# A change to a kernel

A Trainium2 kernel in raw Bass. Each change is traced through the code before it is run; then its result is given, and at the end why.

## The inputs

From the reference program:

~~~python
D_MODEL = 1024
BATCH = 1
SEQ = 256
DEPTH = 2
MIX_W = 512
N_BRANCH = 4
POOL_WINDOWS = (2, 4, 8, 16)
POOL_GROUPS = 4
POOL_GW = MIX_W // POOL_GROUPS
ATT_HEADS = 8
ATT_KV_HEADS = 2
HEAD_DIM = 64
ROPE_DIM = HEAD_DIM // 4
ROPE_THETA = 500000.0
IDX_HEADS = 8
IDX_DIM = 32
IDX_ROPE_DIM = IDX_DIM // 4
TOPK_MAX = 256
Q_BLOCK = 128
CONV_KERNEL = 31
SSM_HEADS = 8
SSM_HEAD_DIM = 64
SSM_GROUPS = 2
SSM_STATE = 64
SSM_CONV = 4
SSM_XBC = MIX_W + 2 * SSM_GROUPS * SSM_STATE
SSM_CHUNK = 128
D_FF = 2816
N_EXPERTS = 8
TOP_K = 2
D_FF_EXPERT = 3584
N_DENSE = (DEPTH + 1) // 2
N_MOE = DEPTH // 2
NORM_EPS = 1e-6
SPLIT_SIZES = (MIX_W, ATT_HEADS * HEAD_DIM, 2 * ATT_KV_HEADS * HEAD_DIM, IDX_HEADS * IDX_DIM, IDX_DIM, IDX_HEADS,
               2 * MIX_W, MIX_W, SSM_XBC, SSM_HEADS, N_BRANCH * D_MODEL)
IN_W = sum(SPLIT_SIZES)
kernel_name = 'hybrid_pool_dsa_conformer_ssd_moe'
~~~

The reference program's inputs, by name, type and shape:

~~~text
x: float32 [1, 256, 1024]
norm_mix: float32 [2, 1024]
w_in: float32 [2, 1024, 7984]
pool_w: float32 [2, 4, 128, 128]
pool_scale: float32 [2, 512]
conv_dw: float32 [2, 31, 512]
conv_b: float32 [2, 512]
conv_ln_g: float32 [2, 512]
conv_ln_b: float32 [2, 512]
ssm_conv_w: float32 [2, 4, 768]
ssm_conv_b: float32 [2, 768]
ssm_dt_bias: float32 [2, 8]
ssm_a_log: float32 [2, 8]
ssm_d: float32 [2, 8]
ssm_norm: float32 [2, 512]
w_br: float32 [2, 4, 512, 1024]
w_out: float32 [2, 1024, 1024]
norm_ffn: float32 [2, 1024]
ffn_w_gate: float32 [1, 1024, 2816]
ffn_w_up: float32 [1, 1024, 2816]
ffn_w_down: float32 [1, 2816, 1024]
moe_router: float32 [1, 1024, 8]
moe_w_gate: float32 [1, 8, 1024, 3584]
moe_w_up: float32 [1, 8, 1024, 3584]
moe_w_down: float32 [1, 8, 3584, 1024]
final_norm: float32 [1024]
~~~

## The kernel

This version passes the check below. Parts that the changes do not touch are left out, as marked.

~~~python
import numpy as np
import concourse.bass as bass
from concourse import mybir
from contextlib import ExitStack
D = 1024
T = 256
NB = T // 128
KT = D // 128
MIX = 512
MG = MIX // 128
F_DENSE = 2816
F_EXP = 3584
# ... lines 13 to 40 left out
CHUNKS = [("a", 2, "A"), ("gt", 2, "A"), ("kiwi", 2, "A"), ("kvqi", 2, "A"), ("q", 2, "A"), ("pool", 2, "A"),
# ... lines 42 to 44 left out
          ("g1h0", 2, "A"), ("g1h1", 2, "A"), ("br1h0", 1, "D"), ("br1h1", 1, "D"),
# ... lines 46 to 60 left out
for _n, _w in (("ident", 128), ("tri", 128), ("ones", 128), ("strict", 128), ("rotq", 128), ("roti", 128),
# ... lines 62 to 70 left out
    PARAMS[_n] = (_c, _w)
    _c += _w
NPARAM = _c
A_P, A_YPAD, A_CACC, A_QK, A_IDX = 0, 2176, 3320, 4344, 5624
A_KI, A_V, A_UPAD, A_XBCP, A_XBC, A_Z, A_GATES = 6392, 6904, 7160, 8248, 9802, 11338, 12362
A_SCORE, A_MASK, A_MISC = 14410, 14794, 15178
A_END = 15178 + 400
A_RAW = 0
A_SG, A_HID = 3 * PANEL, 3 * PANEL + 1024
def build(nc, x_d, gains_d, consts_d, params_d, w_in, w_br, w_out, fg, fu, fd, mg, mu, md, out_d):
    f32, f32r, i32 = mybir.dt.float32, mybir.dt.float32r, mybir.dt.int32
    ALU, ACT, AX = mybir.AluOpType, mybir.ActivationFunctionType, mybir.AxisListType
    ctx = ExitStack()
    with ctx:
        def sb(name, shape, dt=f32):
            return ctx.enter_context(nc.sbuf_tensor(name, shape, dt))
        def sem(name):
            return ctx.enter_context(nc.semaphore(name))
        raw_ring = sb("raw_ring", [128, MRING * PANEL])
        hi_ring = sb("hi_ring", [128, HRING, PANEL], f32r)
        lo_ring = sb("lo_ring", [128, HRING, PANEL], f32r)
        x = sb("x", [128, NB, D])
        hT_hi = sb("hT_hi", [128, KT, T], f32r)
        hT_lo = sb("hT_lo", [128, KT, T], f32r)
        act_hi = sb("act_hi", [128, 2048], f32r)
        act_lo = sb("act_lo", [128, 2048], f32r)
        hid_hi = sb("hid_hi", [128, 2, STEP_F], f32r)
        hid_lo = sb("hid_lo", [128, 2, STEP_F], f32r)
        pick = sb("pick", [128, NB, 128], f32r)
        pickT = sb("pickT", [128, NB, 128], f32r)
        ident_r = sb("ident_r", [128, 128], f32r)
        rt_hi = sb("rt_hi", [128, 64], f32r)
        rt_lo = sb("rt_lo", [128, 64], f32r)
        consts = sb("consts", [128, NCONST])
        params = sb("params", [128, NPARAM])
        gain = sb("gain", [128, D])
        mrg = sb("mrg", [128, 2 * D])
        arena = sb("arena", [128, A_END])
        small = sb("small", [128, 64])
        meta = sb("meta", [1, 4], i32)
        pairs = [ctx.enter_context(nc.psum_tensor(f"pair{i}", [128, 1024], f32)) for i in range(2)]
        aux = ctx.enter_context(nc.psum_tensor("aux", [128, 2048], f32))
        def C(n):
            return consts[:, CONSTS[n][0]:CONSTS[n][0] + CONSTS[n][1]]
        def W(n, i=0, k=1):
            o = PARAMS[n][0]
            return params[:, o + i:o + i + k]
        def ar(o, n):
            return arena[:, o:o + n]
        def ar3(o, a, b):
            return arena[:, o:o + a * b].rearrange("p (a b) -> p a b", b=b)
        def raw(slot):
# ... lines 123 to 128 stand in the diff
        x_in, ident_in, const_in, param_in, gain_in, stored = sem("x_in"), sem("ident_in"), sem("const_in"), sem("param_in"), sem("gain_in"), sem("stored")
        hi_ready, lo_ready, panel_used = sem("hi_ready"), sem("lo_ready"), sem("panel_used")
        emptied = {"A": sem("emptied_by_act"), "D": sem("emptied_by_dve")}
        v_done, a_done = sem("v_done"), sem("a_done")
        names = ["squared", "meaned", "rooted", "normed", "turned", "hT_hi_done", "hT_lo_done",
                 "ki_turned", "ki_copied", "rotated", "roped", "k_swapped", "k_copied", "indexed", "relued", "scored",
                 "masked", "glued", "conved", "ln_summed", "centred", "ln_squared", "ln_varied", "ln_rooted",
                 "ln_scaled", "ln_sig", "pooled", "pool_mixed", "branch_f", "branch_hi", "branch_lo", "merged_done",
                 "merged_hi", "merged_lo", "logits_done", "logits_read", "negmax_done", "exped", "probs_done",
                 "probs_turned", "probs_copied", "attended", "att_copied", "xbc_sig", "xbc_done",
                 "dt_abs", "dt_exp", "dt_plus", "dt_ln", "dt_done", "a_exp", "xs_turned", "xd_done", "cb_done", "cbm_done",
                 "acol_done", "acol_read", "arow_done", "arow_read", "decay_exp", "mixm_done", "y_done", "y_read", "z_sig",
                 "gated", "rms_squared", "rms_summed", "rms_rooted", "merge_read", "out_read",
                 "gu_silu", "hid_done", "hid_hi_done", "hid_lo_done", "hid_turned", "down_done", "down_read",
                 "router_split", "routed_T", "routed_copied", "routed", "route_read", "route_exp", "masks_done", "counted", "tables_done", "pick_done",
                 "pick_turned", "pickT_done", "gathered", "hx_hi_done", "hx_lo_done", "oe_hi_done", "oe_lo_done",
                 "scattered", "x_added", "meta_done", "hN_hi_done", "hN_lo_done", "final_done", "ident_done", "pads_done",
                 "extra_done", "router_hi", "xbc_tap", "one_set", "z_done", "dense_added"]
        S = {n: sem(n) for n in names}
        block = ctx.enter_context(nc.Block())
        MIX_BASE = [0, MIX_PANELS + DENSE_PANELS]
        DENSE_BASE = MIX_PANELS
        EXP_BASE = MIX_BASE[1] + MIX_PANELS
        uses = [0] * FRING
        MSLOT = [[], []]
        DENSE_USE0, EXP_USE0 = None, None
        for L in range(2):
            for i in range(MIX_PANELS):
                s = i % MRING
                MSLOT[L].append((s, uses[s]))
                uses[s] += 1
            if L == 0:
                DENSE_USE0 = list(uses)
                for i in range(DENSE_PANELS):
                    uses[i % FRING] += 1
            else:
                EXP_USE0 = list(uses)
        MREADY = [{}, {}]
        last_user = {}
        def ev(L, name):
            who = CHUNKS[CH_INDEX[name]][2]
            n = sum(1 for c in CHUNKS[:CH_INDEX[name] + 1] if c[2] == who)
            return emptied[who], L * (N_EVA if who == "A" else N_EVD) + n
        def pair_of(name):
            return pairs[CH_INDEX[name] % 2]
        def used_after(L, name):
            return MIX_BASE[L] + CH_PANEL[name] + CHUNKS[CH_INDEX[name]][1]
        def pos_a(s):
            return 3 * s - 1 if not (isinstance(s, int) and s == 0) else 0
        def pos_d(s, n):
            return 3 * n - 1 if isinstance(s, int) and s == n - 1 else 3 * s + 4
        def ffn_span(n):
# ... lines 181 to 297 left out
        def _(act):
# ... lines 299 to 303 left out
            def to_hi(p, slot, use, cols, h=None):
# ... lines 305 to 307 left out
                nc.scalar.activation(hi_ring[:, h, 0:cols], raw(slot)[:, 0:cols], ACT.Copy).then_inc(hi_ready, 1)
# ... lines 309 to 324 left out
            def norm_hi(n):
                for j in range(4):
                    act.wait_ge(S["turned"], 4 * n + j + 1)
                    nc.scalar.activation(hT_hi[:, 2 * j:2 * j + 2, :].rearrange("p k t -> p (k t)"),
                                         aux[:, j * 512:(j + 1) * 512], ACT.Copy).then_inc(S["hT_hi_done"], 1)
            def mixer(L):
# ... lines 331 to 341 left out
                def evac(out, in_, func=ACT.Copy, scale=1.0, last=False):
# ... lines 343 to 352 left out
                if L == 0:
                    act.wait_ge(ident_in, 16)
                    nc.scalar.activation(ident_r[:, :], C("ident"), ACT.Copy).then_inc(S["ident_done"], 1)
                after("a")
                evac(ar(A_P, 1024), pair_of("a")[:, :], last=True)
                after("gt")
                evac(ar(A_P + 1024, 1024), pair_of("gt")[:, :], ACT.Sigmoid, last=True)
                after("kiwi")
                g = pair_of("kiwi")
                for b in range(NB):
                    evac(ar3(A_KI + b * 128, 4, 32), g[:, b * 40:b * 40 + 32].unsqueeze(1).broadcast_to([128, 4, 32]))
# ... lines 364 to 372 left out
                evac(ar3(A_UPAD, 4, PPAD + T)[:, :, PPAD:], pair_of("pool")[:, :].rearrange("p (g t) -> p g t", t=T), last=True)
                act.wait_ge(S["ki_turned"], L + 1)
                nc.scalar.activation(ar(A_IDX + 512, 256), aux[:, 0:256], ACT.Copy).then_inc(S["ki_copied"], 1)
                after("xbc0")
                evac(ar3(A_XBCP, 6, SPAD + T)[:, 0:4, SPAD:], pair_of("xbc0")[:, :].rearrange("p (g t) -> p g t", t=T), last=True)
                after("xbc1")
                g = pair_of("xbc1")
                evac(ar3(A_XBCP, 6, SPAD + T)[:, 4:6, SPAD:], g[:, 0:512].rearrange("p (g t) -> p g t", t=T))
# ... lines 381 to 385 left out
                    h = int(name[3])
                    evac(ar(A_GATES + h * 1024, 1024), pair_of(name)[:, :], ACT.Sigmoid, last=True)
                def branch_hi(i, src=A_UPAD):
                    nc.scalar.activation(act_hi[:, (i % 2) * 1024:(i % 2 + 1) * 1024], ar(src, 1024), ACT.Copy)\
                       .then_inc(S["branch_hi"], 1)
                def relu(b):
                    act.wait_ge(S["indexed"], 2 * L + b + 1)
                    if b == 0:
                        act.wait_ge(S["pooled"], L + 1)
                    else:
                        act.wait_ge(S["scored"], 2 * L + b)
                    w = 128 * (b + 1)
                    nc.scalar.activation(ar3(A_P, 8, w).rearrange("p (h j) w -> p j h w", j=4),
                                         aux[:, :].rearrange("p (j c) -> p j c", j=4)[:, :, 0:2 * w]
                                         .rearrange("p j (h w) -> p j h w", w=w), ACT.Relu).then_inc(S["relued"], 1)
                act.wait_ge(S["centred"], L + 1)
                nc.scalar.activation(ar(A_YPAD, 1024), ar(A_CACC, 1024), ACT.Square).then_inc(S["ln_squared"], 1)
                act.wait_ge(S["dt_abs"], L + 1)
                nc.scalar.activation(ar(A_MISC + 48, 16), ar(A_MISC + 48, 16), ACT.Exp, scale=-1.0).then_inc(S["dt_exp"], 1)
                nc.scalar.activation(ar(A_MISC + 112, 8), W("a_log", 0, 8), ACT.Exp).then_inc(S["a_exp"], 1)
                act.wait_ge(S["dt_plus"], L + 1)
                nc.scalar.activation(ar(A_MISC + 80, 16), ar(A_MISC + 64, 16), ACT.Ln).then_inc(S["dt_ln"], 1)
                after("z")
                evac(ar(A_Z, 1024), pair_of("z")[:, :], last=True)
                act.wait_ge(*ev(L, "lnvar"))
                nc.scalar.activation(ar(A_MISC + 128, T), ar(A_MISC + 128, T), ACT.Sqrt).then_inc(S["ln_rooted"], 1)
                hi_upto(CH_PANEL["g2h1"] + 1)
                act.wait_ge(S["ln_scaled"], L + 1)
                for g in range(MG):
                    ins = nc.scalar.activation(ar(A_YPAD + g * T, T), ar(A_CACC + g * T, T), ACT.Sigmoid,
                                               scale=W("ln_g", g), bias=W("ln_b", g))
                ins.then_inc(S["ln_sig"], 1)
                gate("g2h0")
                hi_upto(CH_PANEL["br2h1"])
                act.wait_ge(S["branch_f"], 2 * L + 1)
                branch_hi(0, A_CACC)
                act.wait_ge(S["k_swapped"], L + 1)
                nc.scalar.activation(ar(A_KI, 256), aux[:, 0:256], ACT.Copy).then_inc(S["k_copied"], 1)
                gate("g2h1")
                relu(0)
                act.wait_ge(S["pool_mixed"], L + 1)
                for g in range(MG):
                    ins = nc.scalar.activation(ar(A_UPAD + g * T, T), pair_of("pooly")[:, g * T:(g + 1) * T], ACT.Copy,
                                               scale=W("pool_scale", g))
                ins.then_inc(emptied["A"], 1)
                act.wait_ge(*ev(L, "pooly"))
                branch_hi(1)
                hi_upto(25)
                relu(1)
                hi_upto(26)
                def exps(u):
                    j, b = u % 4, u // 4
# ... lines 438 to 451 stand in the diff
                    nc.scalar.activation(ar(A_UPAD + j * T + b * 128, 128), aux[:, 1536 + j * 128:1664 + j * 128], ACT.Copy)\
                       .then_inc(S["att_copied"], 1)
                act.wait_ge(S["branch_lo"], 4 * L + 2)
                for u in range(8):
                    hi_upto(UNIT_PANEL + u + 2)
# ... lines 457 to 464 stand in the diff
                        gate("g0h1", "br2h1")
                    if u == 6:
                        gate("g1h0", "br0h0")
# ... lines 468 to 473 stand in the diff
                gate("g1h1", "br0h1")
                def decay(h):
                    act.wait_ge(S["arow_read"], 8 * L + h + 1)
                    e = A_YPAD + (h % 2) * 384
                    nc.scalar.activation(ar(e, 384), ar(e, 384), ACT.Exp).then_inc(S["decay_exp"], 1)
                for h in range(8):
                    if h % 2 == 0:
                        hi_upto(HEAD_PANEL + h // 2 + 3)
                    decay(h)
                gate("g3h0", "br1h0")
                hi_upto(CH_PANEL["br3h0"] + 1)
                act.wait_ge(S["gated"], L + 1)
                nc.scalar.activation(ar(A_P, 1024), ar(A_XBCP, 1024), ACT.Square).then_inc(S["rms_squared"], 1)
                act.wait_ge(*ev(L, "rmsum"))
                nc.scalar.activation(ar(A_MISC + 128, T), ar(A_MISC + 128, T), ACT.Sqrt).then_inc(S["rms_rooted"], 1)
                act.wait_ge(S["branch_f"], 2 * L + 2)
                branch_hi(3)
                gate("g3h1", "br1h1")
                hi_upto(CH_PANEL["out0"] + 1)
                for h in range(2):
                    hi_upto(CH_PANEL["out0"] + 2 + h)
                    act.wait_ge(*ev(L, f"br3h{h}"))
                    act.wait_ge(panel_used, used_after(L, f"br{BR_ORDER[2 + h]}h1"))
                    nc.scalar.activation(act_hi[:, h * 1024:(h + 1) * 1024], mrg[:, h * 1024:(h + 1) * 1024], ACT.Copy)\
                       .then_inc(S["merged_hi"], 1)
                hi_upto(MIX_PANELS)
            def ffn_stream(base, use0, n, silu, hid_hi_op, ahead=False, start=lambda: None, middle=lambda: None, last=lambda: None):
                def hi(c, i):
                    slot = c % FRING
                    to_hi(base + c + 6 * i, slot, use0(slot) + c // FRING + i, PANEL, (BASE_MOD[0] + c) % HRING)
                def step(s0, i):
                    silu(s0, i)
                    if s0 < n - 1:
                        hi(3 * s0 + 3, i)
                        if s0 == 1:
                            middle()
                        hid_hi_op(s0, i)
                        hi(3 * s0 + 4, i)
                        if s0 < n - 2:
                            hi(3 * s0 + 5, i)
                    else:
                        hi(3 * n - 1, i)
                        hid_hi_op(s0, i)
                        last()
                if not ahead:
                    hi(0, 0)
                    hi(1, 0)
                start()
                hi(2, 0)
                step(0, 0)
                step(1, 0)
                reps = ffn_span(n)
# ... lines 526 to 544 left out
            def dense_hid_hi(s0, i):
# ... lines 546 to 549 left out
                nc.scalar.activation(act_hi[:, o:o + 512], ar(A_HID + o, 512), ACT.Copy).then_inc(S["hid_hi_done"], 1)
# ... lines 551 to 554 left out
            nc.scalar.activation(rt_hi[:, :], W("router", 0, 64), ACT.Copy).then_inc(S["router_hi"], 1)
# ... lines 556 to 559 left out
            nc.scalar.activation(act_hi[:, :], mrg[:, :], ACT.Copy).then_inc(S["hN_hi_done"], 1)
            act.wait_ge(S["routed_T"], 1)
            nc.scalar.activation(arena[0:8, A_MISC:A_MISC + 256], aux[0:8, 1024:1280], ACT.Copy).then_inc(S["routed_copied"], 1)
            act.wait_ge(S["route_read"], 1)
            nc.scalar.activation(small[:, 12:14], small[:, 10:12], ACT.Exp).then_inc(S["route_exp"], 1)
            def hx_hi(j):
                act.wait_ge(S["gathered"], j + 1)
                nc.scalar.activation(hT_hi[:, 0:4, :].rearrange("p k t -> p (k t)"), aux[:, 1024:2048], ACT.Copy)\
                   .then_inc(S["hx_hi_done"], 1)
            def expert(j, first=False):
# ... lines 570 to 577 left out
                def hid_hi_op(s0, i):
# ... lines 579 to 581 left out
                    nc.scalar.activation(hid_hi[:, s0 % 2, :], pairs[s0 % 2][:, 512:512 + STEP_F], ACT.Copy)\
                       .then_inc(S["hid_hi_done"], 1)
                def pickT_copy():
                    act.wait_ge(S["pick_turned"], j + 1)
                    nc.scalar.activation(pickT[:, :, :].rearrange("p b t -> p (b t)"), aux[:, 1024:1280], ACT.Copy)\
# ... lines 587 to 589 left out
            def output_hi(j):
                act.wait_ge(panel_used, EXP_BASE + (j + 1) * EXP_PANELS)
                nc.scalar.activation(hT_hi[:, 4:8, :].rearrange("p k t -> p (k t)"), aux[:, 0:1024], ACT.Copy)\
# ... lines 593 to 611 left out
        def _(pe):
# ... lines 613 to 621 left out
            def norm(n):
                if n == 0:
                    pe.wait_ge(ident_in, 16)
                for b in range(NB):
                    pe.wait_ge(S["normed"], 2 * n + b + 1)
                    for k in range(KT):
                        ins = pe.transpose(aux[:, k * T + b * 128:k * T + (b + 1) * 128], hN[:, b, k * 128:(k + 1) * 128],
                                           C("ident"))
                        if b == NB - 1 and k % 2:
                            ins.then_inc(S["turned"], 1)
            def mixer(L):
# ... lines 633 to 653 left out
                def t_panel(name, kh, groups=4, width=512):
                    g = pair_of(name)
                    if kh == 0:
                        free(name)
                    if name == "a":
                        pe.wait_ge(S["hT_lo_done"], 8 * L + 2 * kh + 2)
                    def body(w):
                        for i in range(groups):
                            ins = t_block(g[:, i * T:(i + 1) * T], w, i * 128, kh, kh == 0 and i % 2 == 0)
                        if name == "xbc1":
                            for b in range(NB):
                                ins = n_block(g[:, 512 + b * 8:520 + b * 8], w, 256, 8, b, kh, kh == 0 and b == 0)
                        return ins
                    panel(width, body)
                def t_chunk(name, groups=4, width=512):
                    for kh in range(2):
                        t_panel(name, kh, groups, width)
# ... lines 671 to 693 left out
                for b in range(NB):
                    ins = pe.transpose(aux[:, b * 128:(b + 1) * 128], ar(A_KI + b * 128, 128), C("ident"))
# ... lines 696 to 701 left out
                for i in range(8):
                    src = ar(A_IDX + i * T, T) if i < 3 else ar(A_QK + (i - 3) * T, T)
                    ins = pe.matmul(aux[:, i * T:(i + 1) * T], C("roti") if i < 3 else C("rotq"), src, start=True, stop=True)
                ins.then_inc(S["rotated"], 1)
                t_chunk("xbc1", 2, 264)
                t_panel("z", 0)
                free("lnsum")
                pe.wait_ge(S["conved"], 4 * CONV_W * (L + 1))
                for g in range(MG):
                    ins = pe.matmul(pair_of("lnsum")[:, 0:T], C("ones"), ar(A_CACC + g * T, T), start=(g == 0), stop=(g == 3))
                ins.then_inc(S["ln_summed"], 1)
                t_panel("z", 1)
                free("lnvar")
                pe.wait_ge(S["ln_squared"], L + 1)
                for g in range(MG):
                    ins = pe.matmul(pair_of("lnvar")[:, 0:T], C("ones"), ar(A_YPAD + g * T, T), start=(g == 0), stop=(g == 3))
                ins.then_inc(S["ln_varied"], 1)
                t_chunk("g2h0")
                t_chunk("g2h1")
                pe.wait_ge(S["roped"], L + 1)
                pe.matmul(aux[:, 0:256], C("swap"), ar(A_QK + 1024, 256), start=True, stop=True).then_inc(S["k_swapped"], 1)
                def index(b):
                    w = 128 * (b + 1)
                    if b == 0:
                        pe.wait_ge(S["k_copied"], L + 1)
                    else:
                        pe.wait_ge(S["relued"], 2 * L + 1)
                    for h in range(8):
                        r = 32 * (h % 4)
                        ins = pe.matmul(aux[:, 512 * (h % 4) + (h // 4) * w:512 * (h % 4) + (h // 4 + 1) * w],
                                        arena[r:r + 32, A_IDX + (h // 4) * T + b * 128:A_IDX + (h // 4) * T + (b + 1) * 128],
                                        arena[r:r + 32, A_IDX + 512:A_IDX + 512 + w], start=True, stop=True)
                    ins.then_inc(S["indexed"], 1)
                index(0)
                free("pooly")
                pe.wait_ge(S["pooled"], L + 1)
                for g in range(MG):
                    o = A_UPAD + g * (PPAD + T) + PPAD
                    ins = pe.matmul(pair_of("pooly")[:, g * T:(g + 1) * T], W("pool_w", g * 128, 128), ar(o, T),
                                    start=True, stop=True)
                ins.then_inc(S["pool_mixed"], 1)
                def branch_panel(i, h):
                    name = f"br{BR_ORDER[i]}h{h}"
                    pe.wait_ge(S["branch_lo"], 4 * L + i + 1)
                    free(name)
                    def body(w):
                        for g in range(4):
                            for k in range(4):
                                o = (i % 2) * 1024 + k * T
                                ins = split_mm(pair_of(name)[:, g * T:(g + 1) * T],
                                               (w[0][:, k, g * 128:(g + 1) * 128], w[1][:, k, g * 128:(g + 1) * 128]),
                                               (act_hi[:, o:o + T], act_lo[:, o:o + T]), k == 0 and g % 2 == 0, k == 3)
                        return ins
                    panel(512, body)
                branch_panel(0, 0)
                index(1)
                branch_panel(0, 1)
                t_panel("g0h0", 0)
                def logits(u):
                    j, b = u % 4, u // 4
                    w = 128 * (b + 1)
                    pe.wait_ge(S["relued"], 2 * L + 2)
                    if u:
                        pe.wait_ge(S["logits_read"], 8 * L + u)
                    for r in range(2):
                        kv = j // 2
                        ko = A_QK + 1024 if kv == r else A_KI
                        ins = pe.matmul(aux[:, r * 512:r * 512 + w],
# ... lines 770 to 784 stand in the diff
                    o = 1536 + j * 128
# ... lines 786 to 792 stand in the diff
                          lambda: branch_panel(1, 0), lambda: branch_panel(1, 1),
                          lambda: t_panel("g1h0", 0), lambda: t_panel("g1h0", 1), lambda: t_panel("g1h1", 0)]
# ... lines 795 to 807 stand in the diff
                    bT, cT = A_XBC + 4 * T, A_XBC + 5 * T
                    pe.matmul(aux[:, o:o + 256], arena[r:r + 64, bT:bT + 128], arena[r:r + 64, cT:cT + 256], start=True, stop=True)
# ... lines 810 to 816 stand in the diff
                pe.matmul(aux[:, 0:8], C("tri"), da[:, 0, :], start=True, stop=True)
                pe.matmul(aux[:, 8:16], C("ones"), da[:, 0, :], start=True, stop=False)
                pe.matmul(aux[:, 8:16], C("tri"), da[:, 1, :], start=False, stop=True).then_inc(S["acol_done"], 1)
                def arows(g):
                    if g == 0:
                        pe.wait_ge(S["acol_read"], L + 1)
                    else:
                        pe.wait_ge(S["arow_read"], 8 * L + 4)
                    for i in range(4):
                        h = 4 * g + i
                        o = i * 256
                        pe.matmul(aux[:, o:o + 256], da[:, 0, h:h + 1].broadcast_to([128, 128]),
                                  consts[:, CONSTS["tri"][0]:CONSTS["tri"][0] + 256], start=True, stop=False)
                        ins = pe.matmul(aux[:, o + 128:o + 256], da[:, 1, h:h + 1].broadcast_to([128, 128]), C("tri"),
                                        start=False, stop=True)
                    ins.then_inc(S["arow_done"], 1)
                def yhead(h):
                    pe.wait_ge(S["mixm_done"], 8 * L + h + 1)
                    if h == 0:
                        pe.wait_ge(S["cbm_done"], L + 1)
                    r, o = 64 * (h % 2), 1024 + (h // 2) * 256
                    m = A_P + 1024 + (h % 2) * 384
                    pe.matmul(aux[r:r + 64, o:o + 256], ar(A_P + h * 64, 64), ar(m, 256), start=True, stop=False)
                    ins = pe.matmul(aux[r:r + 64, o + 128:o + 256], ar(A_P + 512 + h * 64, 64), ar(m + 256, 128),
                                    start=False, stop=True)
                    ins.then_inc(S["y_done"], 1)
                arows(0)
                beside = [lambda: branch_panel(2, 0), lambda: branch_panel(2, 1), lambda: t_panel("g3h0", 0),
                          lambda: t_panel("g3h0", 1)]
                for k in range(4):
                    beside[k]()
                    if k == 1:
                        arows(1)
                    yhead(2 * k)
                    yhead(2 * k + 1)
                t_panel("g3h1", 0)
                free("rmsum")
                pe.wait_ge(S["rms_squared"], L + 1)
                for g in range(MG):
                    ins = pe.matmul(pair_of("rmsum")[:, 0:T], C("ones"), ar(A_P + g * T, T), start=(g == 0), stop=(g == 3))
                ins.then_inc(S["rms_summed"], 1)
                t_panel("g3h1", 1)
                branch_panel(3, 0)
                branch_panel(3, 1)
                for h in range(2):
                    name = f"out{h}"
                    free(name)
                    for kh in range(2):
                        pe.wait_ge(S["merged_lo"], 2 * L + kh + 1)
                        def body(w):
                            for b in range(NB):
                                for k in range(4):
# ... lines 869 to 940 left out
            for b in range(NB):
                ins = pe.transpose(aux[:, b * 8:b * 8 + 8], arena[0:8, A_MISC + b * 128:A_MISC + (b + 1) * 128],
                                   consts[0:8, CONSTS["ident"][0]:CONSTS["ident"][0] + 8])
# ... lines 944 to 946 left out
            pe.matmul(aux[:, 512:520], C("strict"), m0, start=True, stop=True)
            pe.matmul(aux[:, 520:528], C("ones"), m0, start=True, stop=False)
            pe.matmul(aux[:, 520:528], C("strict"), m1, start=False, stop=True)
            pe.matmul(aux[:, 528:536], C("ones"), m0, start=True, stop=False)
            pe.matmul(aux[:, 528:536], C("ones"), m1, start=False, stop=True).then_inc(S["counted"], 1)
# ... lines 952 to 959 left out
            def expert(j, first=False):
# ... lines 961 to 973 left out
                def turn(s0, i):
                    pe.wait_ge(S["hid_done"], d0 + s0 + 2 * i + 1)
                    for k in range(2):
                        ins = pe.transpose(pairs[s0 % 2][:, 512 + k * 128:640 + k * 128],
                                           ar(A_HID + (s0 % 2) * 512 + k * 128, 128), C("ident"))
# ... lines 979 to 1034 left out
        def _(dve):
# ... lines 1036 to 1061 left out
            def mixer(L, add_dense=None):
# ... lines 1063 to 1075 left out
                upad = ar3(A_UPAD, 4, PPAD + T)
                ypad = ar3(A_YPAD, 4, CPAD + T)
                xpad = ar3(A_XBCP, 6, SPAD + T)
# ... lines 1079 to 1087 left out
                link(nc.vector.tensor_tensor(ypad[:, :, CPAD:], ar3(A_P, 4, T), ar3(A_P + 1024, 4, T), ALU.mult))
                c0 = 4 * CONV_W * L
                for t in range(CONV_W):
                    for g in range(MG):
                        i = t * MG + g
                        src = ypad[:, g, t:t + T]
                        dst = ar(A_CACC + g * T, T)
# ... lines 1095 to 1106 left out
                cacc = ar3(A_CACC, 4, T)
# ... lines 1108 to 1111 left out
                link(nc.vector.tensor_tensor(ar3(A_MISC + 16, 2, 8), ar3(A_MISC + 16, 2, 8),
# ... lines 1113 to 1117 left out
                for o, n, rot, cs, sn in ((A_IDX, 3, 0, "cosi", "sini"), (A_QK, 5, 3 * T, "cosq", "sinq")):
                    v = ar3(o, n, T)
                    r = ar3(A_P, n, T)
                    link(nc.vector.tensor_tensor(r, aux[:, rot:rot + n * T].rearrange("p (n t) -> p n t", t=T),
                                                 C(sn).unsqueeze(1).broadcast_to([128, n, T]), ALU.mult))
                    link(nc.vector.tensor_tensor(v, v, C(cs).unsqueeze(1).broadcast_to([128, n, T]), ALU.mult))
# ... lines 1124 to 1141 left out
                s1, s2 = ar3(A_P, 4, PPAD + T), ar3(A_P + 4 * (PPAD + T), 4, PPAD + T)
                link(nc.vector.memset(ar(A_P, 8 * (PPAD + T)).rearrange("p (g t) -> p g t", t=PPAD + T)[:, :, 0:PPAD], 0.0))
# ... lines 1144 to 1164 left out
                for g in range(MG):
                    ins = nc.vector.tensor_scalar(ar(A_CACC + g * T, T), ar(A_CACC + g * T, T), W("ln_g", g), W("ln_b", g),
                                                  ALU.mult, ALU.add)
                link(ins)
                nc.vector.tensor_tensor(ar(A_CACC, 1024), ar(A_CACC, 1024), ar(A_YPAD, 1024), ALU.mult).then_inc(S["branch_f"], 1)
# ... lines 1170 to 1187 left out
                def score(b):
# ... lines 1189 to 1192 left out
                    for h in range(8):
                        ins = nc.vector.scalar_tensor_tensor(sc, ar(A_P + h * w, w), ar(A_MISC + 8 * b + h, 1),
# ... lines 1195 to 1202 left out
                    best = small[:, 16:24]
                    for _ in range(rounds):
                        link(nc.vector.max(best, sc))
                        link(nc.vector.match_replace(sc, best, sc, TAKEN))
                def topk_mask(b):
                    w = 128 * (b + 1)
                    mask = ar(A_MASK + 128 * b, w)
                    link(nc.vector.tensor_scalar(mask, ar(A_SCORE + 128 * b, w), TAKEN, None, ALU.is_equal))
                    link(nc.vector.tensor_tensor(mask[:, w - 128:w], mask[:, w - 128:w], C("causal"), ALU.mult))
                    link(nc.vector.tensor_scalar(mask, mask, 1.0, -FAR, ALU.subtract, ALU.mult))
                branch_lo(0, A_CACC)
                lo_upto(24)
                branch_lo(1)
                score(0)
                take(0, 2)
                merge(0, 0)
                lo_upto(25)
                take(0, TOPK // 8 - 2)
                topk_mask(0)
                merge(0, 1)
                lo_upto(26)
                def dt_finish():
                    dve.wait_ge(S["dt_plus"], L + 1)
                    link(nc.vector.tensor_scalar(mi(384), mi(64), 1.0, None, ALU.subtract))
                    dve.wait_ge(S["dt_ln"], L + 1)
                    link(nc.vector.tensor_scalar(mi(64), mi(384), 0.0, None, ALU.is_equal))
                    nc.vector.tensor_tensor(mi(80), mi(80), mi(64), ALU.add)
                    link(nc.vector.tensor_tensor(mi(384), mi(384), mi(64), ALU.add))
                    link(nc.vector.reciprocal(mi(384), mi(384)))
                    link(nc.vector.tensor_tensor(mi(80), mi(80), mi(384), ALU.mult))
                    link(nc.vector.tensor_tensor(mi(80), mi(80), mi(48), ALU.mult))
                    link(nc.vector.scalar_tensor_tensor(mi(16), mi(16), 0.0, mi(80), ALU.max, ALU.add))
                    dve.wait_ge(S["a_exp"], L + 1)
                    nc.vector.scalar_tensor_tensor(ar3(A_MISC + 32, 2, 8), ar3(A_MISC + 16, 2, 8), -1.0,
                                                   mi(112, 8).unsqueeze(1).broadcast_to([128, 2, 8]), ALU.mult, ALU.mult)\
                      .then_inc(S["dt_done"], 1)
                taps = [(t, g) for t in range(SSM_W) for g in range(6)]
                def ssm_taps(k):
                    for _ in range(k):
                        t, g = taps.pop(0)
                        src, dst = xpad[:, g, t:t + T], ar(A_XBC + g * T, T)
                        i = t * 6 + g
                        if t == 0:
                            ins = nc.vector.tensor_scalar(dst, src, W("ssm_w", g * SSM_W), W("ssm_b", g), ALU.mult, ALU.add)
                        else:
                            dve.wait_ge(S["xbc_tap"], 24 * L + i - 5)
                            ins = nc.vector.scalar_tensor_tensor(dst, src, W("ssm_w", g * SSM_W + t), dst, ALU.mult, ALU.add)
                        ins.then_inc(S["xbc_tap"], 1)
                for u in range(8):
                    j, b = u % 4, u // 4
                    w = 128 * (b + 1)
# ... lines 1254 to 1260 stand in the diff
                    dve.wait_ge(S["logits_read"], 8 * L + u + 1)
                    nc.vector.tensor_reduce(mi(96, 2), lg, AX.X, ALU.max, negate=True).then_inc(S["negmax_done"], 1)
                    if u < 6:
                        ssm_taps(4)
                    dve.wait_ge(S["exped"], 8 * L + u + 1)
                    link(nc.vector.reciprocal(mi(100, 2), mi(98, 2)))
                    nc.vector.tensor_tensor(pr, pr, mi(100, 2).unsqueeze(2).broadcast_to([128, 2, w]), ALU.mult)\
                      .then_inc(S["probs_done"], 1)
                    if u == 0:
                        score(1)
                    elif u < 4:
                        take(1, (3, 3, 2)[u - 1])
                        if u == 3:
                            topk_mask(1)
                    elif u < 6:
                        merge(1, u - 4)
                        if u == 5:
                            dt_finish()
                    elif u == 6:
                        dve.wait_ge(S["xbc_sig"], L + 1)
                        nc.vector.tensor_tensor(ar(A_XBC, 1536), ar(A_XBC, 1536), ar(A_P, 1536), ALU.mult).then_inc(S["xbc_done"], 1)
                lo_upto(HEAD_PANEL + 1)
                dve.wait_ge(S["xs_turned"], L + 1)
                for b in range(NB):
                    dst = ar3(A_P + b * 512, 8, 64)
                    ins = nc.vector.tensor_tensor(dst, aux[:, b * 512:(b + 1) * 512].rearrange("p (h d) -> p h d", d=64),
                                                  mi(16 + 8 * b, 8).unsqueeze(2).broadcast_to([128, 8, 64]), ALU.mult)
                ins.then_inc(S["xd_done"], 1)
                branch_lo(2)
                dve.wait_ge(S["cb_done"], L + 1)
                for g in range(2):
                    o, c = A_CACC + 384 * g, 1024 + 512 * g
                    nc.vector.tensor_tensor(ar(o, 128), aux[:, c:c + 128], C("tri"), ALU.mult)
                    nc.vector.tensor_copy(ar(o + 128, 128), aux[:, c + 128:c + 256])
                    ins = nc.vector.tensor_tensor(ar(o + 256, 128), aux[:, c + 256:c + 384], C("tri"), ALU.mult)
                ins.then_inc(S["cbm_done"], 1)
                dve.wait_ge(S["acol_done"], L + 1)
                nc.vector.tensor_copy(mi(64), aux[:, 0:16]).then_inc(S["acol_read"], 1)
                dve.wait_ge(S["acol_read"], L + 1)
                dve.wait_ge(S["cbm_done"], L + 1)
                def seg(h):
                    dve.wait_ge(S["arow_done"], 2 * L + h // 4 + 1)
                    if h >= 2:
                        dve.wait_ge(S["mixm_done"], 8 * L + h - 1)
                    e, o = A_YPAD + (h % 2) * 384, (h % 4) * 256
                    nc.vector.tensor_scalar(ar(e, 256), aux[:, o:o + 256], mi(64 + h, 1), 0.0, ALU.subtract, ALU.min)
                    nc.vector.tensor_scalar(ar(e + 256, 128), aux[:, o + 128:o + 256], mi(72 + h, 1), 0.0, ALU.subtract,
                                            ALU.min).then_inc(S["arow_read"], 1)
                def mixm(h):
                    dve.wait_ge(S["decay_exp"], 8 * L + h + 1)
                    if h >= 2:
                        dve.wait_ge(S["y_done"], 8 * L + h - 1)
                    e, q = A_YPAD + (h % 2) * 384, A_P + 1024 + (h % 2) * 384
                    nc.vector.tensor_tensor(ar(q, 384), ar(e, 384), ar(A_CACC + 384 * (h // 4), 384), ALU.mult)\
# ... lines 1315 to 1329 left out
                y = ar3(A_XBCP, 4, T)
# ... lines 1331 to 1434 left out
            mask, lgt, oh0, key, oh1, l2 = (ar3(R + 16 * k, 2, 8) for k in range(6))
            comb_t = ar3(R + 96, 2, SLOTS)
            pos_t = ar3(R + 96 + 2 * SLOTS, 2, SLOTS)
            p1 = ar3(R + 96 + 4 * SLOTS, 2, 8)
# ... lines 1439 to 1441 left out
            tmp = ar3(R + 224, 2, 8)
            rev = C("rev8").unsqueeze(1).broadcast_to([128, 2, 8])
            def make_pick(j):
                for b in range(NB):
                    ins = nc.vector.tensor_scalar(pick[:, b, :], C("iota"), arena[:, bass.ds(R + 96 + 2 * SLOTS + b * SLOTS + j, 1)],
# ... lines 1447 to 1481 left out
            for r in range(EXTRA):
# ... lines 1483 to 1491 left out
                link(nc.vector.tensor_tensor(tmp[:, 0, :], sel, C("iota8"), ALU.mult))
# ... lines 1493 to 1549 left out
def constants():
# ... lines 1551 to 1554 left out
    put("ident", np.eye(128))
# ... lines 1556 to 1589 left out
    for L in range(2):
# ... lines 1591 to 1609 left out
~~~

## The check

Each version is built for the chip and then run in the instruction-level simulator with its race detector on. The run must end, and the outputs must be finite and agree with the reference within bounds. A version can fail by a data race, a semaphore race, a deadlock, NaN or inf, wrong values, a read of memory that it has not written, or a refusal by the build. The simulator fills memory that was never written with NaN and refuses most reads of bytes that still belong to an earlier tile.

## Change 1, to the kernel above

~~~diff
--- before.py
+++ after.py
@@ -123,6 +123,8 @@
             if slot < MRING:
                 return raw_ring[:, slot * PANEL:(slot + 1) * PANEL]
             return arena[:, A_RAW + (slot - MRING) * PANEL:A_RAW + (slot - MRING + 1) * PANEL]
+        PROBS = (A_CACC + 512, A_P + 1536)
+        PROBS_T = (A_YPAD, A_YPAD + 512)
         hN = mrg[:, :].rearrange("p (b d) -> p b d", b=NB)
         merged = mrg[:, :].rearrange("p (g t) -> p g t", t=T)
         raw_in = [sem(f"raw_in{i}") for i in range(FRING)]
@@ -438,14 +440,16 @@
                     w = 128 * (b + 1)
                     act.wait_ge(S["negmax_done"], 8 * L + u + 1)
                     for r in range(2):
-                        ins = nc.scalar.activation(ar(A_CACC + 512 + r * 256, w), ar(A_CACC + r * 256, w), ACT.Exp,
+                        ins = nc.scalar.activation(ar(PROBS[u % 2] + r * 256, w), ar(A_CACC + r * 256, w), ACT.Exp,
                                                    bias=ar(A_MISC + 96 + r, 1), accum_out=ar(A_MISC + 98 + r, 1))
                     ins.then_inc(S["exped"], 1)
                 def probs_out(u):
                     j, b = u % 4, u // 4
                     act.wait_ge(S["probs_turned"], 8 * L + u + 1)
+                    if u > 1:
+                        act.wait_ge(S["attended"], 8 * L + u - 1)
                     n = 2 * (b + 1) * 128
-                    nc.scalar.activation(ar(A_YPAD, n), aux[:, 1024:1024 + n], ACT.Copy).then_inc(S["probs_copied"], 1)
+                    nc.scalar.activation(ar(PROBS_T[u % 2], n), aux[:, 1024:1024 + n], ACT.Copy).then_inc(S["probs_copied"], 1)
                 def att_out(u):
                     j, b = u % 4, u // 4
                     act.wait_ge(S["attended"], 8 * L + u + 1)
@@ -457,8 +461,9 @@
                     exps(u)
                     hi_upto(UNIT_PANEL + u + 3)
                     if u:
-                        att_out(u - 1)
-                    probs_out(u)
+                        probs_out(u - 1)
+                    if u > 1:
+                        att_out(u - 2)
                     if u == 0:
                         gate("g0h0", "br2h0")
                     if u == 2:
@@ -468,6 +473,8 @@
                         act.wait_ge(S["xbc_tap"], 24 * (L + 1))
                         nc.scalar.activation(ar(A_P, 1536), ar(A_XBC, 1536), ACT.Sigmoid).then_inc(S["xbc_sig"], 1)
                         nc.scalar.activation(ar(A_XBCP, 1024), ar(A_Z, 1024), ACT.Sigmoid).then_inc(S["z_sig"], 1)
+                probs_out(7)
+                att_out(6)
                 att_out(7)
                 act.wait_ge(S["att_copied"], 8 * (L + 1))
                 branch_hi(2)
@@ -770,15 +777,20 @@
                                         arena[64 * r:64 * r + 64, A_QK + j * T + b * 128:A_QK + j * T + (b + 1) * 128],
                                         arena[64 * r:64 * r + 64, ko:ko + w], start=True, stop=True)
                     ins.then_inc(S["logits_done"], 1)
+                def turn_probs(u):
+                    j, b = u % 4, u // 4
+                    nb = b + 1
+                    pe.wait_ge(S["probs_done"], 8 * L + u + 1)
+                    if u:
+                        pe.wait_ge(S["probs_copied"], 8 * L + u)
+                    for r in range(2):
+                        for s in range(nb):
+                            o = 1024 + (r * nb + s) * 128
+                            ins = pe.transpose(aux[:, o:o + 128], ar(PROBS[u % 2] + r * 256 + s * 128, 128), C("ident"))
+                    ins.then_inc(S["probs_turned"], 1)
                 def attend(u):
                     j, b = u % 4, u // 4
                     nb = b + 1
-                    pe.wait_ge(S["probs_done"], 8 * L + u + 1)
-                    for r in range(2):
-                        for s in range(nb):
-                            o = 1024 + (r * nb + s) * 128
-                            ins = pe.transpose(aux[:, o:o + 128], ar(A_CACC + 512 + r * 256 + s * 128, 128), C("ident"))
-                    ins.then_inc(S["probs_turned"], 1)
                     pe.wait_ge(S["probs_copied"], 8 * L + u + 1)
                     if b:
                         pe.wait_ge(S["att_copied"], 8 * L + j + 1)
@@ -786,7 +798,7 @@
                     for r in range(2):
                         for s in range(nb):
                             v = ar(A_V + s * 128 + (j // 2) * 64, 64)
-                            ins = pe.matmul(aux[64 * r:64 * r + 64, o:o + 128], v, ar(A_YPAD + (r * nb + s) * 128, 128),
+                            ins = pe.matmul(aux[64 * r:64 * r + 64, o:o + 128], v, ar(PROBS_T[u % 2] + (r * nb + s) * 128, 128),
                                             start=(s == 0), stop=(s == nb - 1))
                     ins.then_inc(S["attended"], 1)
                 beside = [lambda: t_panel("g0h0", 1), lambda: t_panel("g0h1", 0), lambda: t_panel("g0h1", 1),
@@ -795,13 +807,21 @@
                 for u in range(8):
                     logits(u)
                     beside[u]()
-                    attend(u)
+                    if u:
+                        turn_probs(u - 1)
+                    if u > 1:
+                        attend(u - 2)
                 pe.wait_ge(S["xbc_done"], L + 1)
+                pe.wait_ge(S["logits_read"], 8 * (L + 1))
                 for b in range(NB):
                     for g in range(MG):
                         ins = pe.transpose(aux[:, b * 512 + g * 128:b * 512 + (g + 1) * 128],
                                            ar(A_XBC + g * T + b * 128, 128), C("ident"))
                 ins.then_inc(S["xs_turned"], 1)
+                t_panel("g1h1", 1)
+                turn_probs(7)
+                attend(6)
+                attend(7)
                 pe.wait_ge(S["att_copied"], 8 * (L + 1))
                 for g in range(2):
                     r, o = 64 * g, 1024 + 512 * g
@@ -810,7 +830,6 @@
                     ins = pe.matmul(aux[:, o + 256:o + 384], arena[r:r + 64, bT + 128:bT + 256],
                                     arena[r:r + 64, cT + 128:cT + 256], start=True, stop=True)
                 ins.then_inc(S["cb_done"], 1)
-                t_panel("g1h1", 1)
                 da = ar3(A_MISC + 32, 2, 8)
                 pe.wait_ge(S["dt_done"], L + 1)
                 pe.wait_ge(S["xd_done"], L + 1)
@@ -1254,7 +1273,7 @@
                     lo_upto(UNIT_PANEL + u + 2)
                     dve.wait_ge(S["logits_done"], 8 * L + u + 1)
                     lg = ar3(A_CACC, 2, 256)[:, :, 0:w]
-                    pr = ar3(A_CACC + 512, 2, 256)[:, :, 0:w]
+                    pr = ar3(PROBS[u % 2], 2, 256)[:, :, 0:w]
                     nc.vector.scalar_tensor_tensor(lg, aux[:, 0:1024].rearrange("p (r c) -> p r c", r=2)[:, :, 0:w], 0.125,
                                                    ar(A_MASK + 128 * b, w).unsqueeze(1).broadcast_to([128, 2, w]),
                                                    ALU.mult, ALU.add).then_inc(S["logits_read"], 1)
~~~

### Trace

1. Hunks in order.
- H1: adds `PROBS = (A_CACC + 512, A_P + 1536)` = arena columns (3832, 1536), and `PROBS_T` = (2176, 2688).
- H2 (ScalarE): `exps` writes `PROBS[u % 2]`. `probs_out` writes `PROBS_T[u % 2]` and gains a wait on `attended >= 8L+u-1` for u>1.
- H3, H4 (ScalarE): trip u runs `exps(u)`, `probs_out(u-1)`, `att_out(u-2)`. The tail is `probs_out(7)`, `att_out(6)`, `att_out(7)`.
- H5, H6 (TensorE): the transposes move into `turn_probs`, with a new wait on `probs_copied >= 8L+u`. `attend` reads `PROBS_T[u % 2]`.
- H7, H8 (TensorE): trip u runs `logits(u)`, `beside[u]`, `turn_probs(u-1)`, `attend(u-2)`. A wait on `logits_read` is added before the xs transposes. `t_panel("g1h1", 1)` moves up, followed by `turn_probs(7)`, `attend(6)`, `attend(7)`.
- H9 (VectorE): `pr` is `PROBS[u % 2]`.

2. Ranges. PROBS[0] is 3832..4344, PROBS[1] is 1536..2048. PROBS_T[0] is 2176..2688, PROBS_T[1] is 2688..3200, below `A_CACC` = 3320. In `aux`, 512 fp32 columns make a bank: logits use banks 0 and 1, transposed probs bank 2 (1024..1536), attention output bank 3 (1536..2048). All new operands are fp32 arena slices of unchanged shape, and nothing is allocated.

3. Does PROBS[1] collide with other users of `A_P`? `relu(1)` writes `ar3(A_P, 8, 256)` = 0..2048, and `score(1)` reads `ar(A_P + h * w, w)`, so h=6,7 read 1536..2048. `score(1)` runs on VectorE at the end of u=0. `exps(1)` waits `negmax_done >= 2`, raised by the VectorE reduce of u=1, which follows `score(1)` in the queue. That reduce itself sits behind `dve.wait_ge(S["logits_read"], ...)`. The increment of `scored` and the links inside `score` are left out. The u=6 sigmoid writes `ar(A_P, 1536)` = 0..1536, ending exactly where PROBS[1] starts. The `xd` write covers 0..1024. `mixm` writes up to 1024+384+384 = 1792, which overlaps PROBS[1]. It comes after `cb_done`, which TensorE raises after `att_copied >= 8`, itself after `turn_probs(7)`. No collision on the printed lines.

4. Does `exps(u)` overwrite PROBS[u%2] before `turn_probs(u-2)` has read it? ScalarE in trip u-1 runs `probs_out(u-2)`, which waits `probs_turned >= u-1`. For u=2, `probs_out(0)` waits for 1. For u=7, `probs_out(5)` waits for 6. That wait precedes `exps(u)` in ScalarE's stream, and closes it. `turn_probs(u)` reads only after `probs_done >= u+1`.

5. PROBS_T reuse. `probs_out(2)` waits `attended >= 1`, which is `attend(0)`, the last reader of slot 0. `probs_out(7)` waits 6, which is `attend(5)`, slot 1. The counts match. The later `seg` writes to `A_YPAD` (up to 2944) follow `cb_done`, hence `attend(7)`.

6. Bank 2. `turn_probs(u)` waits `probs_copied >= u`, so the ScalarE read of unit u-1 is complete before the overwrite. `probs_out(u)` waits `probs_turned >= u+1`. The cb matmul at `o = 1024` follows `att_copied >= 8`, which needs `attend(7)`, which waited `probs_copied >= 8`. Ordered both ways.

7. Banks 0 and 1. The xs transposes overwrite `aux[:, 0:1024]`. Before, `attend(7)` ordered them after the last logits read. Now `pe.wait_ge(S["logits_read"], 8 * (L + 1))` does so directly.

8. Bank 3. `attend(u)` writes `o = 1536 + j * 128`, and `att_out(u)` reads `aux[:, 1536 + j * 128:1664 + j * 128]`: all four j lie in one bank, over all 128 partitions. The Trainium skill, page "PSUM — Partial Sum Buffer", states that two engines on the same bank and quadrant collide even at disjoint columns, and that guards go by bank.
In the old order ScalarE ran `att_out(u-1)` and then `probs_out(u)`, and `attend(u)` waited for `probs_copied >= u+1`. The read of unit u-1 stood ahead of the increment that released `attend(u)`.

9. The new order in the loop. Is `attend(u+1)` kept off `att_out(u)`? With L=0: `att_out(0)` runs in ScalarE trip 2, after `probs_out(1)`. `attend(1)` waits only `probs_copied >= 2`, raised by `probs_out(1)`, before `att_out(0)`. So the direct wait does not cover it. But `attend(1)` is in TensorE trip 3, behind `turn_probs(2)`, which waits `probs_done >= 3` (from `exps(2)`, before `att_out(0)`) and `probs_copied >= 2`. `logits(3)` waits `logits_read >= 3`, from VectorE. None of these follows `att_out(0)`. The `beside[3]` waits (`branch_lo`, `free`) may add an order through lines left out. For u=4..7 the wait is `att_copied >= j+1`, which for `attend(5)` is 2, the copy of unit 1, not of unit 4. In-loop overlap is possible on the printed lines.

10. The tail. TensorE issues `turn_probs(7)`, `attend(6)`, `attend(7)` back to back. ScalarE issues `probs_out(7)`, `att_out(6)`, `att_out(7)`. `att_out(6)` waits `attended >= 7` and reads 1792..1920. `attend(7)` waits `probs_copied >= 8` (from `probs_out(7)`) and `att_copied >= 4`, long met, and writes 1920..2048. Both are released by `probs_out(7)` and `attend(6)`. No left-out call stands between them on either engine. Nothing orders the ScalarE read of bank 3 with the TensorE write to bank 3, and they start at about the same moment: `probs_out(7)` completes, TensorE begins four matmuls, ScalarE issues its copy. Likewise `attend(6)` against `att_out(5)`. The bytes are disjoint, the bank and quadrants are the same.

11. Deadlock? VectorE u=6 waits `xbc_sig`, raised in ScalarE trip 6 after `probs_out(5)`, `att_out(4)`, `gate("g1h0", "br0h0")`. These need TensorE trip 6 (`beside[6]` completes g1h0, `turn_probs(5)`, `attend(4)`), which needs `probs_done >= 6`, raised earlier. TensorE trip 7 needs `probs_done >= 7`, raised before the `xbc_sig` wait. `t_panel("g1h1", 1)` now precedes `turn_probs(7)` and needs its hi and lo panels. ScalarE runs `hi_upto(UNIT_PANEL + 10)` before `probs_out(6)`; VectorE runs `lo_upto(UNIT_PANEL + 9)` at the start of u=7. `beside` has eight entries, so g1h1's second panel is UNIT_PANEL+8 if UNIT_PANEL names `beside[0]`'s panel, and a count of +9 includes it. The definitions of `UNIT_PANEL` and `lo_upto` are left out. The order of panels on TensorE is unchanged, so ring slots free as before. No cycle on the printed lines.

12. Semaphores. Each of `probs_turned`, `probs_copied`, `attended`, `att_copied` still has one incrementing engine and eight increments per layer, in order of u. Each threshold names one increment.

13. Weighing. Byte-level hazards in SBUF and in banks 0 to 2 are closed by steps 3 to 7, with `score(1)` resting partly on left-out lines. No deadlock or semaphore fault shows. What remains is bank 3: TensorE writes of `attend(u+1)` unordered with the ScalarE read of `att_out(u)`, possible from unit 0 and without any ordering line in the tail. The columns differ, so a detector working by bytes alone would let it through with right values. The check counts PSUM bank conflicts as races, so the forecast is a data race in bank 3 of `aux`.

Verdict before the run: it fails with a data race (chance of passing: 35 in 100).

### Result

The version failed with a data race.

~~~text
PsumBankConflict: PSUM bank conflict (core 0): PE WRITE(aux) and the earlier Activation READ(aux) both use PSUM bank 7, partitions 0-31, and nothing orders them: the earlier instruction is Activation instruction #85 and engine PE is only synchronized with Activation instructions through #84.
Prior Instruction I-1177 : ACT Activation wait:S[attended]>=1 out=[dt.float32@arena_set+7160:[[15578, 128], [1, 128]]] in=[dt.float32@aux_set+1536:[[2048, 128], [1, 128]], 0, 1, 0] func=ActivationFunctionType.Copy  update:S[att_copied]++1
Current Instruction I-4072 :  PE Matmult wait:S[probs_copied]>=2 out=[dt.float32@aux_set+1664:[[2048, 64], [1, 128]]] in=[dt.float32@arena_set+2688:[[15578, 128], [1, 128]], dt.float32@arena_set+6904:[[15578, 128], [1, 64]]] start_tensor_calc=True stop_tensor_calc=True tile_size=(128, 64) tile_position=(0, 0) 
~~~

## Trying a fix

Step 9 found it. I-1177 is `att_out(0)` reading `aux` column 1536; I-4072 is `attend(1)` writing column 1664 after `probs_copied` >= 2. `attend(u)` needs `att_copied >= 8 * L + u`. That also replaces the `j + 1` count and covers step 10's tail.

~~~diff
--- before.py
+++ after.py
@@ -793,6 +793,6 @@
                     nb = b + 1
                     pe.wait_ge(S["probs_copied"], 8 * L + u + 1)
-                    if b:
-                        pe.wait_ge(S["att_copied"], 8 * L + j + 1)
+                    if u:
+                        pe.wait_ge(S["att_copied"], 8 * L + u)
                     o = 1536 + j * 128
                     for r in range(2):
~~~

Every attention write to bank 3 now follows the copy of the previous unit, in the loop and in the tail. In TensorE trip u the wait names `att_out(u-3)`, which ScalarE issues in trip u-1 and which needs only `attend(u-3)`, so no cycle appears. For u of 4 or more the new count is never below j+1. A second fault, hidden in the moved panel or in left-out lines, remains the main risk. Chance of passing: 87 in 100.

The patched version passed the check.

The run confirms that `8 * L + u` orders bank 3 under the race detector; the patched version was not run on a chip. It cures the fault: `attend(u)` now starts after `att_out(u - 1)` has completed, and the two share bank and quadrants. By the printed lines, issuing `att_out(u - 2)` before `probs_out(u - 1)`, tail included, would also do; that order was not run. The forecast's "needs only `attend(u-3)`" is false: `exps(u-1)`, `hi_upto` and `probs_out(u-2)` precede it in ScalarE's queue.

## Why change 1 failed

The rule is from the Trainium skill, page "PSUM — Partial Sum Buffer": two engines on one bank and quadrant need ordering, even at disjoint columns. Before the change, the `probs_copied` wait in `attend(u)` covered the read in `att_out(u - 1)`. Change 1 issues `probs_out(u)` ahead of `att_out(u - 1)`, so the same wait no longer covers it.

A chip is exposed too: by that page, accesses that overlap in time raise `PSUM_COLLISION` (status 1004) and the reader mostly gets wrong data. Whether they overlap on a chip was not tried.

The trace in hindsight. Steps 8 and 9 decided it: the bank rule, then the pair of units. Step 9 left open whether the left-out waits of `beside[3]` add an order; the message shows that they add none that covers the read. Step 13 noted that a detector working by bytes alone would let this through and held that the check counts bank conflicts, which the run bore out. Step 10's tail pairs were not reported, since the loop pair came first; the patched version orders them too. Steps 3 and 11 rested on left-out lines (`score`, `UNIT_PANEL`, `lo_upto`); the patched version leaves those lines unchanged and ended cleanly in the simulator.

To carry over. When a pipeline is deepened so that a PSUM evacuation moves behind the instruction whose semaphore releases the next matmul, recheck every matmul against every ScalarE or VectorE read of the same bank and quadrant, not only of the same columns. Do it for the loop and for the drained tail separately.
